# A change to a kernel

A Trainium2 kernel in raw Bass. Each change is traced through the code before it is run; then its result is given, and at the end why.

## The inputs

From the reference program:

~~~python
D_MODEL = 1024
BATCH = 1
SEQ = 512
DEPTH = 2
N_EVEN = (DEPTH + 1) // 2
N_ODD = DEPTH // 2
NSA_HEADS = 8
HEAD_DIM = 64
KV_GROUPS = 2
HEADS_PER_GROUP = NSA_HEADS // KV_GROUPS
N_BRANCH = 3
CMP_BLOCK = 32
CMP_STRIDE = 16
CMP_HIDDEN = 128
SEL_BLOCK = 64
SEL_TOPK = 8
WINDOW = 512
Q_BLOCK = 128
FORCE_BONUS = 1e4
NEG = -1e30
POOL_WIDTH = D_MODEL // 2
POOL_WINDOWS = (2, 4, 8, 16)
POOL_GROUPS = len(POOL_WINDOWS)
POOL_GROUP_DIM = POOL_WIDTH // POOL_GROUPS
NSA_WIDTH = NSA_HEADS * HEAD_DIM
KV_WIDTH = KV_GROUPS * HEAD_DIM
GATE_WIDTH = NSA_HEADS * N_BRANCH
IN_WIDTH = NSA_WIDTH + N_BRANCH * 2 * KV_WIDTH + GATE_WIDTH + POOL_WIDTH
MIX_WIDTH = NSA_WIDTH + POOL_WIDTH
CONV_WIDTH = 31
FFN_HIDDEN = -(-8 * D_MODEL // (3 * 256)) * 256
DEPTH_2 = 1
GLA_HEADS = 4
GLA_DK = 64
GLA_DV = 128
GLA_QK_DIM = GLA_HEADS * GLA_DK
GLA_V_DIM = GLA_HEADS * GLA_DV
GATE_RANK = 16
GATE_NORMALIZER = 16.0
CHUNK = 64
CONV_DIM = 512
CONV_WIDTH_2 = 3
IN_DIM = sum(IN_SPLITS)
def setup_inputs(seed=0):
    out = dict(first_inputs(seed))
    for name, value in second_inputs(seed + 1).items():
        if name != "x":
            out[name + "_2"] = value
    return out
def setup_inputs(seed=0):
    import zlib
    import numpy as np
    out = dict(_drawn_inputs(seed))
    spreads = {}
    factors = {'cmp_pos_k': 8.0,
     'conv_b_pw1': 3.768,
     'conv_ln_b': 4.489,
     'conv_b_pw2': 2.701,
     'b_gate_2': 3.8,
     'gn_g_2': 3.755,
     'ln3_g_2': 27.76}
    for name, (base, spread) in spreads.items():
        noise = np.random.default_rng([zlib.crc32(name.encode()), seed]).standard_normal(out[name].shape)
        drawn = base * np.exp(spread * noise) if base else spread * noise
        out[name] = __import__('jax').numpy.asarray(drawn.astype(out[name].dtype))
    for name, factor in factors.items():
        out[name] = (out[name] * factor).astype(out[name].dtype)
    return out
~~~

## The kernel

This version passes the check below. Parts that the changes do not touch are left out, as marked.

~~~python
from contextlib import ExitStack
import concourse.bass as bass
from concourse import mybir
F32 = mybir.dt.float32
F32R = mybir.dt.float32r
ALU = mybir.AluOpType
ACT = mybir.ActivationFunctionType
AXX = mybir.AxisListType.X
P = 128
S = 512
TB = S // P
D = 1024
KD = D // P
SLOT = 2048
NH, GR, HPG, DH = 8, 2, 4, 64
NCMP = 31
NCP = 32
FH = 2816
KF = FH // P
KHALF = KF // 2
IN1 = 1816
CONV = 31
CPAD = CONV - 1
PPAD = 16
CH = 64
NCH = S // CH
GH, GDK, GDV = 4, 64, 128
LEVELS = (32, 16, 8, 4, 2, 1)
PHASES = [
# ... lines 30 to 41 left out
NPANEL, NTILE = _n, _t
PARAMS = [("mix_norm", 16), ("ffn_norm", 16), ("final_norm", 8), ("ln1_g_2", 8), ("ln2_g_2", 8), ("ln3_g_2", 8),
          ("lnf_g_2", 8), ("pool_scale", 4), ("conv_b_pw1", 16), ("conv_b_dw", 8), ("conv_ln_g", 8),
          ("conv_ln_b", 8), ("conv_b_pw2", 8), ("b_gate_2", 2), ("gn_g_2", 1)]
COL = {}
# ... lines 47 to 54 left out
NORMS = [COL["mix_norm"], COL["ffn_norm"], COL["mix_norm"] + 8, COL["ffn_norm"] + 8, COL["final_norm"],
# ... lines 56 to 58 left out
OFF = {3: 0, 2: 512, 0: 896, 1: 1024}
class Chain:
    def __init__(self, eng, sem):
        self.eng, self.sem, self.base, self.j = eng, sem, 0, 0
    def link(self, ins):
        ins.then_inc(self.sem, 1)
        self.j += 1
        self.eng.wait_ge(self.sem, self.base + self.j)
    def loop(self, i, per):
        self.before = self.base + self.j
        self.base, self.j, self.per = i * per + self.before, 0, per
    def done(self, count):
        assert self.j == self.per, self.j
        self.base, self.j = self.before + count * self.per, 0
def program(nc, t):
    ctx = ExitStack()
    with ctx:
        def sb(name, shape, dt=F32):
            return ctx.enter_context(nc.sbuf_tensor(name, shape, dt))
        sems = {}
        def sem(name):
            if name not in sems:
                sems[name] = ctx.enter_context(nc.semaphore(name))
            return sems[name]
# ... lines 83 to 100 left out
        def region(parts):
            got = []
            with ExitStack() as r:
                for name, shape, dt in parts:
                    got.append(r.enter_context(nc.sbuf_tensor(name, shape, dt)))
            return got
# ... lines 107 to 142 left out
        ps = [ctx.enter_context(nc.psum_tensor(f"ps{i}", [P, S], F32)) for i in range(8)]
# ... lines 144 to 146 left out
        def bank(tile):
            return ps[tile % 4]
        block = ctx.enter_context(nc.Block())
        @block.sync
        def _(sp):
            def load(n, slot, halves):
                if not (isinstance(n, int) and n < 2):
                    sp.wait_ge(split_done, n - 1)
                for dst, src in halves:
                    sp.dma_start(dst, src).then_inc(raw_full[slot], 16)
            def slot8(s):
                return raw[:, s].rearrange("p (k j c) -> p k j c", k=KD, j=2)
            def cols256(w, c0, s):
                v = w.rearrange("(k p) n -> p k n", p=P)
                r = raw[:, s].rearrange("p (k c) -> p k c", k=KD)
                return [(r[:, 0:4, :], v[:, 0:4, c0]), (r[:, 4:8, :], v[:, 4:8, c0])]
            def pair(w, c0, c1, s):
                v = w.rearrange("(k p) n -> p k n", p=P)
                r = slot8(s)
                return [(r[:, :, 0, :], v[:, :, c0]), (r[:, :, 1, :], v[:, :, c1])]
            def straight(name, count, halves):
                for i in range(count):
                    n = N0[name] + i
                    load(n, n % 2, halves(i, n % 2))
            def looped(name, count, halves):
                with sp.Fori(0, count // 2) as i:
                    for j in range(2):
                        n = N0[name] + j
                        load(2 * i + n, n % 2, halves(2 * i + j, n % 2))
# ... lines 176 to 197 left out
            def ffn(up, dn, wg, wu, wd, off):
                looped(up, KF, lambda i, s: pair2(wg, bass.ds(i * 128, 128), wu, bass.ds(off + i * 128, 128), s))
                wdv = wd.rearrange("(h k p) n -> p h k n", p=P, h=2)
                r = [raw[:, s, 0:KHALF * P].rearrange("p (k c) -> p k c", k=KHALF) for s in range(2)]
                n = N0[dn]
                with sp.Fori(0, KD) as m:
                    for h in range(2):
                        s = (n + h) % 2
                        load(2 * m + n + h, s, [
                            (r[s][:, 0:6, :], wdv[:, h, 0:6, bass.ds(m * P, P)]),
                            (r[s][:, 6:KHALF, :], wdv[:, h, 6:KHALF, bass.ds(m * P, P)])])
            def pair2(wa, c0, wb, c1, s):
                r = slot8(s)
                return [(r[:, :, 0, :], wa.rearrange("(k p) n -> p k n", p=P)[:, :, c0]),
                        (r[:, :, 1, :], wb.rearrange("(k p) n -> p k n", p=P)[:, :, c1])]
            ffn("up1", "dn1", t["ffn_w_gate"][0], t["ffn_w_up"][0], t["ffn_w_down"][0], 0)
            w = t["conv_w_pw1"][0]
            looped("pw1", 8, lambda i, s: pair(w, bass.ds(i * 128, 128), bass.ds(i * 128 + D, 128), s))
            looped("pw2", 4, lambda i, s: cols256(t["conv_w_pw2"][0], bass.ds(i * 256, 256), s))
            ffn("up2", "dn2", t["ffn_w_gate"][1], t["ffn_w_up"][1], t["ffn_w_down"][1], 0)
            w2 = t["w_in_2"][0]
            straight("qk2", 2, lambda i, s: cols256(w2, bass.ds(256 * i, 256), s))
            straight("v2", 2, lambda i, s: cols256(w2, bass.ds(512 + 256 * i, 256), s))
            straight("g2", 2, lambda i, s: cols256(w2, bass.ds(1024 + 256 * i, 256), s))
            straight("glr", 1, lambda i, s: [
                (slot8(s)[:, a:a + 4, 0, 0:16], w2.rearrange("(k p) n -> p k n", p=P)[:, a:a + 4, 1536:1552])
                for a in (0, 4)])
            straight("cb2", 2, lambda i, s: cols256(w2, bass.ds(1552 + 256 * i, 256), s))
            looped("ccx", 4, lambda i, s: pair(w2, bass.ds(i * 128 + 2064, 128), bass.ds(i * 128 + 2576, 128), s))
            looped("mix2", 4, lambda i, s: cols256(t["w_out_2"][0], bass.ds(i * 256, 256), s))
            ffn("up3", "dn3", t["w_gate_upffn_2"][0], t["w_gate_upffn_2"][0], t["w_down_2"][0], FH)
            def ple(i, s):
                r = raw[:, s, 0:1280].rearrange("p (k c) -> p k c", c=P)
                return [(r[:, 0:8], t["w_ple_gate_2"][0].rearrange("(k p) n -> p k n", p=P)[:, :, bass.ds(i * P, P)]),
                        (r[:, 8:10], t["w_ple_proj_2"][0].rearrange("(k p) n -> p k n", p=P)[:, :, bass.ds(i * P, P)])]
# ... lines 233 to 238 left out
        def _(pool):
# ... lines 240 to 264 left out
            own = Chain(pool, sem("pool_seq"))
            def stage(u, r, g, first):
                if not first:
                    pool.wait_ge(sem("s_ready"), u - 1)
                    pool.wait_ge(sem("nmax_ready"), u - 1)
                h = slice(g * DH, (g + 1) * DH)
                own.link(pool.tensor_copy(slope_st[:, g:g + 1], slopes[:, bass.ds(r + g * HPG, 1)]))
                own.link(pool.tensor_copy(q_st[h, :], q_sb[h, bass.ds(r, 1), :]))
                pool.tensor_tensor(biast[:, g, :], dist[:, :], slope_st[:, g:g + 1].broadcast_to([P, S]), ALU.mult)\
                    .then_inc(sem("staged"), 1)
            def stage_rest(b):
                with pool.Fori(0, HPG - 1) as r:
                    own.loop(r, 2 * GR)
                    for g in range(GR):
                        stage(2 * r + (8 * b + g + 2), r + 1, g, False)
                    own.done(HPG - 1)
            pool.wait_ge(bank_free, T0["q"] + 8)
            for g in range(GR):
                stage(g, 0, g, True)
            for gi in range(4):
                pool.wait_ge(bank_free, T0["u"] + gi + 5)
                src, lo, w = up[:, gi], 0, 2 << gi
                for lev in range(gi + 1):
# ... lines 288 to 291 left out
                    src = dst
                pool.tensor_scalar(src[:, PPAD + w:], src[:, PPAD + w:], 1.0 / w, None, ALU.mult)
                own.link(pool.tensor_tensor(src[:, PPAD:PPAD + w], src[:, PPAD:PPAD + w], pinv[:, 0:w], ALU.mult))
                pool.tensor_tensor(up[:, gi, PPAD:], src[:, PPAD:], up[:, gi, PPAD:], ALU.subtract)\
# ... lines 296 to 298 left out
            for g in range(GR):
                stage(8 + g, 0, g, False)
            stage_rest(1)
            pool.wait_ge(bank_free, T0["qk2"] + 4)
# ... lines 303 to 312 left out
        def _(act):
            seq = Chain(act, sem("act_seq"))
            def hi(n, i=0):
                act.wait_ge(raw_full[n % 2], 32 * i + 32 * (n // 2 + 2))
                if n >= 2:
                    act.wait_ge(panel_done, 2 * i + (n - 1))
                act.activation(whi[:, n % 2], raw[:, n % 2], ACT.Copy).then_inc(hi_done, 1)
            def square(q, k, src, kk=None):
                if q or k >= 2:
                    act.wait_ge(sem("sq_added"), k + (8 * q - 1))
                act.activation(sq[:, (k if kk is None else kk) % 2], src, ACT.Square).then_inc(sem("sq_ready"), 1)
            def cast(dst, src, name, scale=1.0):
                act.activation(dst, src, ACT.Copy, scale=scale).then_inc(sem(name), 1)
            def gain(q, k):
                return par[:, bass.ds(NORMS[q] + k, 1)]
            def root(q):
                act.wait_ge(sem("sumsq"), q + 1)
                act.activation(rstd[:, :], ps[4][:, :], ACT.Sqrt, bias=(eps5 if q == LN else eps6)[:, :],
                               scale=1.0 / D).then_inc(sem("std_ready"), 1)
            hi(0)
            act.wait_ge(sem("consts_set"), 1)
            for k in range(2):
                act.wait_ge(sem("setup_copied"), k + 1)
                square(MIX, k, x[:, k])
            act.wait_ge(sem("setup_copied"), KD + 1)
            for k in range(KD):
                cast(act_hi[:, k], x[:, k], f"xhi{MIX}", gain(MIX, k))
                if k >= 2:
                    square(MIX, k, x[:, k])
            root(MIX)
            for name, count, _ in PHASES[:4]:
                for i in range(count):
                    hi(N0[name] + i + 1)
            hi(N0["gate"] + 1)
            act.wait_ge(bank_free, T0["gate"] + 5)
            act.activation(gsig, t1[0:24, 0], ACT.Sigmoid).then_inc(sem("gate_sig"), 1)
            for i in range(2):
                hi(N0["u"] + i + 1)
            for j, name in enumerate(("ck", "cv")):
                act.wait_ge(sem("cmp_set"), j + 1)
                if j:
                    act.wait_ge(panel_done, N0["cv"])
                cast(cmp_hi[:, :, :], cmpf[:, :, :], "cmp_hi")
                hi(N0[name] + 1)
                act.wait_ge(bank_free, T0[name] + 5)
                act.activation(ghid[:, j], t1[:, j, 0:62], ACT.Gelu_apprx_tanh).then_inc(sem("ghid_ready"), 1)
            act.wait_ge(sem("c_shifted"), 1)
            act.activation(s_sb[:, 0, 0:1024], s_sb[:, 0, 0:1024], ACT.Exp).then_inc(sem("c_exp"), 1)
            act.wait_ge(sem("c_pv"), 2)
            act.activation(acc[:, 1], ps[1][:, :], ACT.Copy)
            act.wait_ge(sem("c_pv"), 4)
            act.activation(acc[:, 3], ps[3][:, :], ACT.Copy).then_inc(sem("pt_a"), 1)
            def exps(u, g):
                act.wait_ge(sem("nmax_ready"), u + 1)
                for qb in range(TB):
                    w = (qb + 1) * P
                    e = s_sb[:, g, OFF[qb]:OFF[qb] + w]
                    ins = act.activation(e, e, ACT.Exp, bias=nmx[:, g, qb:qb + 1], accum_out=sm[:, g, qb:qb + 1])
                ins.then_inc(sem("p_ready"), 1)
            def copy_pt(u):
                act.wait_ge(sem("pt_ready"), 3 * u + 1)
                act.wait_ge(sem("pv_ready"), u + 1)
                act.activation(pt[:, 0:512], ps[6][:, :], ACT.Copy).then_inc(sem("pt_a"), 1)
                act.wait_ge(sem("pt_ready"), 3 * u + 3)
                act.activation(pt[:, 1024:1280], ps[6][:, 0:256], ACT.Copy).then_inc(sem("pt_a"), 1)
            for b in range(2):
                for g in range(GR):
                    exps(8 * b + g, g)
                with act.Fori(0, HPG - 1) as r:
                    for g in range(GR):
                        copy_pt(2 * r + (8 * b + g))
                        exps(2 * r + (8 * b + g + 2), g)
                for g in range(GR):
                    copy_pt(8 * b + 6 + g)
            for gi in range(4):
                act.wait_ge(sem("d_ready"), gi + 1)
                cast(act_hi[:, 4 + gi], up[:, gi, PPAD:], "d_hi")
            hi(N0["pool"] + 1)
            for k in range(4):
                act.wait_ge(sem("oT_ready"), k + 1)
                cast(act_hi[:, k], ps[4 + k][:, :], "o_hi")
            for gi in range(4):
                act.wait_ge(bank_free, T0["pool"] + gi + 5)
                cast(act_hi[:, 4 + gi], t1[:, gi % 2], "y_hi")
            def late(q, name, extra=None):
                for i in range(4):
                    hi(N0[name] + i + 1)
                    for k in (2 * i, 2 * i + 1):
                        act.wait_ge(bank_free, T0[name] + k + 5)
                        square(q, k, x[:, k])
                act.wait_ge(panel_done, N0[name] + 4)
                for k in range(KD):
                    cast(act_hi[:, k], x[:, k], f"xhi{q}", gain(q, k))
            late(FFN1, "mix")
            def ffn(f, q, up_, dn, qn):
                root(q)
                with act.Fori(0, KF // 2) as i:
                    for j in range(2):
                        hi(N0[up_] + j + 1, i)
                        act.wait_ge(bank_free, 4 * i + (T0[up_] + 2 * j + 5))
                        act.activation(t3[:, j], t1[:, j], ACT.Silu).then_inc(sem("silu_ready"), 1)
                        act.wait_ge(sem("hidden_set"), 2 * i + (KF * f + j + 1))
                        cast(hid_hi[:, bass.ds(2 * i + j, 1), :], t1[:, j], "hidden_hi")
                with act.Fori(0, 2) as i:
                    for j in range(4):
                        for h in range(2):
                            hi(N0[dn] + 2 * j + h + 1, 4 * i)
                        act.wait_ge(bank_free, 4 * i + (T0[dn] + j + 5))
                        square(qn, 4 * i + j, x[:, bass.ds(4 * i + j, 1), :], j)
                        if qn != FINAL:
                            cast(act_hi[:, bass.ds(4 * i + j, 1), :], x[:, bass.ds(4 * i + j, 1), :],
                                 f"xhi{qn}", gain(qn, 4 * i + j))
            ffn(0, FFN1, "up1", "dn1", CONVIN)
            root(CONVIN)
            with act.Fori(0, 4) as i:
                for j in range(2):
# ... lines 429 to 481 left out
            for h in range(GH):
                act.wait_ge(sem("go_sum"), h + 1)
                act.wait_ge(sem("go_rstd"), h) if h else None
                act.activation(t3[:, h % 2], ps[h][:, :], ACT.Sqrt, bias=eps6[:, :], scale=1.0 / GDV)\
                    .then_inc(sem("go_std"), 1)
# ... lines 487 to 497 left out
            def ple(i, j, more):
                if more:
                    hi(N0["ple"] + j + 1, i)
                act.wait_ge(bank_free, 4 * i + (T0["ple"] + 2 * j + 5))
                act.activation(t3[:, j], t1[:, j], ACT.Sigmoid).then_inc(sem("ple_sig"), 1)
                act.wait_ge(sem("ple_x"), 2 * i + (j + 1))
                square(OUT, 2 * i + j, x[:, bass.ds(2 * i + j, 1), :], j)
            with act.Fori(0, 3) as i:
                for j in range(2):
                    ple(i, j, True)
            ple(3, 0, True)
            ple(3, 1, False)
            root(OUT)
        @block.tensor
        def _(pe):
            def mm3(out, lhs, rhs, start, stop):
                pe.matmul(out, lhs[0], rhs[0], start=start, stop=False)
                pe.matmul(out, lhs[0], rhs[1], start=False, stop=False)
                return pe.matmul(out, lhs[1], rhs[0], start=False, stop=stop)
            def slot(n, k, width=256, c0=0):
                a = slice(k * width + c0, k * width + c0 + P)
                return whi[:, n % 2, a], wlo[:, n % 2, a]
            def act_k(k):
                return act_hi[:, k], act_lo[:, k]
            def tile(T, i4, lhs, rhs, ks, sig, start=True, stop=True, act_wait=None):
                if start:
                    pe.wait_ge(bank_free, i4 + (T + 1))
                for k in ks:
                    if act_wait:
                        pe.wait_ge(sem(act_wait), k + 1)
                    ins = mm3(bank(T)[:, :], lhs(k), rhs(k), start and k == ks[0], stop and k == ks[-1])
                ins.then_inc(sig, 1)
            def panel2(name, j, i=0, lhs=None, act_wait=None, after=None):
                n, T = N0[name] + j, T0[name] + 2 * j
                pe.wait_ge(split_done, 2 * i + (n + 1))
                for c in range(2):
                    f = lhs(n, c) if lhs else (lambda k: slot(n, k, 256, c * P))
                    tile(T + c, 4 * i, f, act_k, range(KD), panel_done if c else tile_done,
                         act_wait=act_wait if c == 0 else None)
                    if c == 0 and after:
                        after()
            def sumsq(q):
                pe.wait_ge(sem("sq_added"), 8 * q + 8)
                pe.matmul(ps[4][:, :], ones[:, :], sqacc[:, :], start=True, stop=True).then_inc(sem("sumsq"), 1)
            pe.wait_ge(sem("ident_in"), 16)
            pe.wait_ge(sem("x_in"), 16 * TB)
# ... lines 544 to 555 left out
            for i in range(2):
                panel2("q", i, act_wait=f"act{MIX}" if i == 0 else None,
                       after=(lambda: sumsq(MIX)) if i == 0 else None)
            panel2("kvc", 0)
            for br, name in enumerate(("kvs", "kvw")):
# ... lines 561 to 566 left out
            pe.wait_ge(split_done, n + 1)
            tile(T0["gate"], 0, lambda k: slot(n, k), act_k, range(KD), panel_done)
            panel2("u", 0)
            pe.wait_ge(sem("gate_sig"), 1)
            for b in range(TB):
                ins = pe.transpose(ps[7][:, b * 24:(b + 1) * 24], gsig[:, b * P:(b + 1) * P], ident[0:24, 0:24])
            ins.then_inc(sem("gT_ready"), 1)
            panel2("u", 1)
            for j, name in enumerate(("ck", "cv")):
                n, T = N0[name], T0[name]
                pe.wait_ge(split_done, n + 1)
                pe.wait_ge(sem("cmp_lo"), j + 1)
                pe.wait_ge(bank_free, T + 1)
                for k in range(16):
                    ins = mm3(bank(T)[:, 0:62], slot(n, k, P), (cmp_hi[:, k], cmp_lo[:, k]), k == 0, k == 15)
                ins.then_inc(panel_done, 1)
                pe.wait_ge(sem("ghid_ready"), j + 1)
                pe.wait_ge(sem("att_consts"), 16 * 7)
                if j == 0:
                    pe.matmul(ps[4][0:DH, 0:62], w2c[:, 0], ghid[:, 0], start=True, stop=True)\
                        .then_inc(sem("kcmp_ready"), 1)
                else:
                    for g in range(GR):
                        ins = pe.matmul(ps[5][0:NCMP, g * DH:(g + 1) * DH], ghid[:, 1, g * NCMP:(g + 1) * NCMP],
                                        w2c[:, 1], start=True, stop=True)
                    ins.then_inc(sem("vcmp_ready"), 1)
            pe.wait_ge(sem("kbd_ready"), 1)
            pe.wait_ge(sem("vbd_ready"), 1)
            pe.wait_ge(bank_free, T0["pool"] + 4)
            for b in range(TB):
                for r in range(HPG):
                    out = ps[b // 2][:, (b % 2) * 256:(b % 2 + 1) * 256].rearrange("p (g r n) -> p g r n", g=GR, r=HPG)
                    ins = pe.matmul(out[:, :, r, :], q_sb[:, r, b * P:(b + 1) * P], kbd[:, :],
                                    start=True, stop=True)
            ins.then_inc(sem("c_scores"), 1)
            pe.wait_ge(sem("c_probs"), 1)
            for g in range(GR):
                for b in range(TB):
                    ins = pe.transpose(ps[6 + g][:, b * P:(b + 1) * P],
                                       s_sb[:, 0, b * 256 + g * P:b * 256 + (g + 1) * P], ident[:, :])
            ins.then_inc(sem("c_pT"), 1)
            pe.wait_ge(sem("c_pT_copied"), 1)
            for b in range(TB):
                for g in range(GR):
                    ins = pe.matmul(ps[b][:, g * 256:(g + 1) * 256], pc_t[:, g, b * P:(b + 1) * P], vbd[:, g],
                                    start=True, stop=True)
                ins.then_inc(sem("c_pv"), 1)
            def scores(u, b, g):
                pe.wait_ge(sem("staged"), u + 1)
                h = slice(g * DH, (g + 1) * DH)
                for qb, bk, c in ((3, 0, 0), (2, 1, 0), (0, 1, 384), (1, 2, 0)):
                    ins = pe.matmul(ps[3 * g + bk][:, c:c + (qb + 1) * P], q_st[h, qb * P:(qb + 1) * P],
                                    k_sb[h, b, 0:(qb + 1) * P], start=True, stop=True)
                ins.then_inc(sem("s_ready"), 1)
            def output(u, b, g):
                def pT(kb, bk, c):
                    for qb in range(kb, TB):
                        o = OFF[qb] + kb * P
                        ins = pe.transpose(ps[bk][:, c + (qb - kb) * P:c + (qb - kb + 1) * P],
                                           s_sb[:, g, o:o + P], ident[:, :])
                    return ins
                pe.wait_ge(sem("p_ready"), u + 1)
                pe.wait_ge(sem("pt_a"), 2 * u + 1)
                pT(0, 6, 0).then_inc(sem("pt_ready"), 1)
                pe.wait_ge(sem("pv_out"), u + 1)
                pT(1, 7, 0)
                pT(3, 7, 384).then_inc(sem("pt_ready"), 1)
                pe.wait_ge(sem("pt_a"), 2 * u + 2)
                pT(2, 6, 0).then_inc(sem("pt_ready"), 1)
                pe.wait_ge(sem("pt_v"), u + 1)
                pe.wait_ge(sem("pt_a"), 2 * u + 3)
                start_of = {0: 0, 1: 512, 3: 896, 2: 1024}
                for qb in range(TB):
                    for kb in range(qb + 1):
                        o = start_of[kb] + (qb - kb) * P
                        ins = pe.matmul(ps[7][:, qb * DH:(qb + 1) * DH], pt[:, o:o + P],
                                        v_tm[:, b, kb, g * DH:(g + 1) * DH], start=kb == 0, stop=kb == qb)
                ins.then_inc(sem("pv_ready"), 1)
            pe.wait_ge(sem("c_done"), 1)
            pe.wait_ge(sem("pt_a"), 1)
            for b in range(2):
                for g in range(GR):
                    scores(8 * b + g, b, g)
                with pe.Fori(0, HPG - 1) as r:
                    for g in range(GR):
                        output(2 * r + (8 * b + g), b, g)
                        scores(2 * r + (8 * b + g + 2), b, g)
                for g in range(GR):
                    output(8 * b + 6 + g, b, g)
            n = N0["pool"]
            pe.wait_ge(split_done, n + 1)
            for gi in range(4):
                pe.wait_ge(sem("d_lo"), gi + 1)
                pe.wait_ge(bank_free, T0["pool"] + gi + 1)
                ins = mm3(bank(T0["pool"] + gi)[:, :], slot(n, gi, P), act_k(4 + gi), True, True)
            ins.then_inc(panel_done, 1)
            pe.wait_ge(sem("pv_out"), 17)
            for k in range(4):
                for b in range(TB):
                    ins = pe.transpose(ps[4 + k][:, b * P:(b + 1) * P], acc[:, b, k * P:(k + 1) * P], ident[:, :])
                ins.then_inc(sem("oT_ready"), 1)
            pe.wait_ge(sem("o_lo"), 4)
            pe.wait_ge(sem("y_lo"), 4)
            with pe.Fori(0, 2) as i:
                for j in range(2):
                    panel2("mix", j, i)
            def ffn(f, q, up_, dn):
                panel2(up_, 0, act_wait=f"act{q}", after=lambda: sumsq(q))
                panel2(up_, 1)
                with pe.Fori(1, KF // 2) as i:
                    for j in range(2):
                        panel2(up_, j, i)
                n, T = N0[dn], T0[dn]
                with pe.Fori(0, 2) as i:
                    for j in range(4):
                        for h in range(2):
                            m = n + 2 * j + h
                            pe.wait_ge(split_done, 8 * i + (m + 1))
                            pe.wait_ge(sem("hidden_lo"), KF * f + KHALF * (h + 1))
                            tile(T + j, 4 * i, lambda k: slot(m, k, P),
                                 lambda k: (hid_hi[:, h * KHALF + k], hid_lo[:, h * KHALF + k]),
                                 range(KHALF), panel_done, start=h == 0, stop=h == 1)
            ffn(0, FFN1, "up1", "dn1")
            panel2("pw1", 0, act_wait=f"act{CONVIN}", after=lambda: sumsq(CONVIN))
            panel2("pw1", 1)
            with pe.Fori(1, 4) as i:
                for j in range(2):
                    panel2("pw1", j, i)
            pe.wait_ge(sem("zsum_ready"), 1)
            pe.matmul(ps[5][:, :], ones[:, :], zsum[:, :], start=True, stop=True).then_inc(sem("zmean_ready"), 1)
            sumsq(LN)
            panel2("pw2", 0, act_wait="zlo")
# ... lines 699 to 703 left out
            sumsq(FINAL)
            panel2("qk2", 0, act_wait=f"act{GLAIN}", after=lambda: sumsq(GLAIN))
            panel2("qk2", 1)
            for name in ("v2", "g2"):
# ... lines 708 to 710 left out
            pe.wait_ge(split_done, n + 1)
            tile(T0["glr"], 0, lambda k: slot(n, k), act_k, range(KD), panel_done)
            pe.wait_ge(bank_free, T0["g2"] + 4)
            for w in range(TB):
# ... lines 715 to 721 left out
            for c in range(2):
                pe.wait_ge(sem("v2_copied"), c + 1)
                pe.matmul(ps[4 + c][:, :], wgu[:, c * P:(c + 1) * P], glr[:, :], start=True, stop=True)\
                    .then_inc(sem("logit_mm"), 1)
            with pe.Fori(0, 2) as i:
                for j in range(2):
                    panel2("ccx", j, i)
            def head(h):
                return slice((h % 2) * GDK, (h % 2 + 1) * GDK), h // 2, (h % 2) * 2 + h // 2
            pe.wait_ge(bank_free, T0["mix2"] + 4)
            for h in range(GH):
                part, c, a = head(h)
                for w in range(TB):
                    ins = pe.matmul(ps[a][:, w * P:(w + 1) * P], k2[part, c, w * P:(w + 1) * P],
                                    q2[part, c, w * P:(w + 1) * P], start=True, stop=True)
                ins.then_inc(sem("self_scores"), 1)
            for lev, m in enumerate(LEVELS):
# ... lines 739 to 743 left out
                for h in (0, 2, 1, 3):
                    part, c, a = head(h)
                    for w in range(TB):
                        o = c * S + w * P
                        right = qd[part, o:o + P].rearrange("p (b t) -> p b t", t=2 * m)[:, :, m:]
                        out = ps[4 + h % 2][:, (c * TB + w) * CH:(c * TB + w + 1) * CH]
                        ins = pe.matmul(out, kd[part, o:o + P], right, start=True, stop=True)
                    if c == 1:
                        ins.then_inc(sem("lev_scores"), 1)
# ... lines 753 to 760 left out
            for ch in range(NCH - 1):
# ... lines 762 to 764 left out
                for c in range(2):
                    ins = pe.matmul(ps[4 + ch % 4][:, c * 256:(c + 1) * 256], kdt[part, w, c, :],
                                    v2[part, w, c * 256:(c + 1) * 256], start=True, stop=True)
                ins.then_inc(sem("update_ready"), 1)
            pe.wait_ge(sem("state_set"), NCH - 1)
            for h in range(GH):
                part, c, a = head(h)
                for w in range(TB):
                    pe.matmul(ps[4 + h][:, w * P:(w + 1) * P], v2[:, w, h * GDV:(h + 1) * GDV],
                              at[:, a, w * P:(w + 1) * P], start=w == 0, stop=False, skip_group_check=True)
                for ch in range(1, NCH):
                    o = c * S + ch * CH
                    ins = pe.matmul(ps[4 + h][:, ch * CH:(ch + 1) * CH], state[part, c, ch, :], qe[part, o:o + CH],
                                    start=False, stop=ch == NCH - 1, skip_group_check=True)
                ins.then_inc(sem("go_ready"), 1)
            for h in range(GH):
                pe.wait_ge(sem("osq_ready"), h + 1)
                pe.matmul(ps[h][:, :], ones[:, :], osq, start=True, stop=True).then_inc(sem("go_sum"), 1)
            pe.wait_ge(sem("go_lo"), GH)
            pe.wait_ge(sem("yc_lo"), 4)
# ... lines 785 to 788 left out
            def ple(i, j, **kw):
                n, T = N0["ple"] + j, T0["ple"] + 2 * j
                pe.wait_ge(split_done, 2 * i + (n + 1))
                tile(T, 4 * i, lambda k: slot(n, k, P), act_k, range(KD), tile_done, act_wait=kw.get("act_wait"))
                if kw.get("act_wait"):
                    sumsq(PLE)
# ... lines 795 to 800 left out
                    pe.wait_ge(sem("pf_done"), 2)
                tile(T + 1, 4 * i, lambda k: slot(n, KD + k, P), lambda k: (pf_hi[:, k], pf_lo[:, k]), range(2),
                     panel_done)
            ple(0, 0, act_wait=f"act{PLE}")
# ... lines 805 to 820 left out
        def _(ve):
            seq = Chain(ve, sem("dve_seq"))
            def lo(n, i=0):
                ve.wait_ge(hi_done, 2 * i + (n + 1))
                ve.tensor_tensor(wlo[:, n % 2], raw[:, n % 2], whi[:, n % 2].bitcast(F32), ALU.subtract)\
                    .then_inc(split_done, 1)
            def first(name, j, i=0):
                ve.wait_ge(tile_done, 2 * i + (F0[name] + j + 1))
                return bank(T0[name] + 2 * j)
            def second(name, j, i=0):
                ve.wait_ge(panel_done, 2 * i + (N0[name] + j + 1))
                return bank(T0[name] + 2 * j + 1)
            def scaled(dst, src, parts=slice(0, P)):
                ve.tensor_tensor(dst, src[parts, :], rstd[parts, :], ALU.mult).then_inc(bank_free, 1)
            def add_square(q, k, kk=None):
                ve.wait_ge(sem("sq_ready"), k + (8 * q + 1))
                if q or k:
                    ve.wait_ge(sem("sq_added"), k + 8 * q)
                ve.tensor_tensor(sqacc[:, :], sqacc[:, :], sq[:, (k if kk is None else kk) % 2], ALU.add)\
                    .then_inc(sem("sq_added"), 1)
            def gain(q, k):
                return par[:, bass.ds(NORMS[q] + k, 1)]
            def low(dst, src, high, wait, count, sig, scale=None):
                ve.wait_ge(sem(wait), count)
                if scale is None:
                    ve.tensor_tensor(dst, src, high.bitcast(F32), ALU.subtract).then_inc(sem(sig), 1)
                else:
                    ve.scalar_tensor_tensor(out=dst, in0=src, scalar=scale, in1=high.bitcast(F32), op0=ALU.mult,
                                            op1=ALU.subtract).then_inc(sem(sig), 1)
            def low_norm(q, k):
                low(act_lo[:, k], x[:, k], act_hi[:, k], f"xhi{q}", k + 1, f"act{q}", gain(q, k))
            def inv(q):
                ve.wait_ge(sem("std_ready"), q + 1)
                ve.memset(sqacc[:, :], 0.0)
                seq.link(ve.reciprocal(rstd[:, :], rstd[:, :]))
# ... lines 856 to 871 left out
            for i in range(2):
# ... lines 873 to 875 left out
                for c in range(2):
                    src = (second if c else first)("q", i)
                    ve.scalar_tensor_tensor(out=q_sb[:, 2 * i + c], in0=src[:, :], scalar=DH ** -0.5, in1=rstd[:, :],
                                            op0=ALU.mult, op1=ALU.mult).then_inc(bank_free, 1)
            lo(N0["kvc"] + 1)
            for j in range(2):
                src = (second if j else first)("kvc", 0)
                scaled(kvc[:, j], src)
            ve.wait_ge(bank_free, T0["kvc"] + 6)
            def spread(j):
                for g in range(GR):
                    for odd in range(2):
                        ins = ve.tensor_copy(c2[odd * DH:(odd + 1) * DH, g, 0:S - odd],
                                             kvc[g * DH:(g + 1) * DH, j, odd:S])
                seq.link(ins)
            def blocks(j):
                pos = par[:, COL["cmp_pos_v" if j else "cmp_pos_k"]:][:, 0:16]
                for g in range(GR):
                    for h in range(2):
                        src = c2[:, g, 16 * h:16 * h + 16 * NCMP].rearrange("p (n l b) -> p l n b", l=8, b=2)[:, :, :, 0]
                        ins = ve.tensor_tensor(cmpf[:, 8 * h:8 * h + 8, g * NCMP:(g + 1) * NCMP], src,
                                               pos[:, 8 * h:8 * h + 8].unsqueeze(2).broadcast_to([P, 8, NCMP]),
                                               ALU.add)
                ins.then_inc(sem("cmp_set"), 1)
            spread(0)
            blocks(0)
            for br, name in enumerate(("kvs", "kvw")):
                lo(N0[name] + 1)
                scaled(k_sb[:, br], first(name, 0))
                src = second(name, 0)
                scaled(vf[:, br], src)
# ... lines 907 to 914 left out
            for c in range(2):
                scaled(up[:, c, PPAD:], (second if c else first)("u", 0))
            ve.wait_ge(sem("gT_ready"), 1)
            seq.link(ve.tensor_copy(g_tm[:, :, :].rearrange("p b c -> p (b c)"), ps[7][:, 0:TB * 24]))
            lo(N0["u"] + 2)
            for c in range(2):
                scaled(up[:, 2 + c, PPAD:], (second if c else first)("u", 1))
            low(cmp_lo[:, :, :], cmpf[:, :, :], cmp_hi[:, :, :], "cmp_hi", 1, "cmp_lo")
            spread(1)
# ... lines 924 to 949 left out
            def over(v):
                return v.unsqueeze(2).broadcast_to([P, 32, NCP])
            seq.link(ve.tensor_reduce(cmx[:, :], c3, AXX, ALU.max))
            ve.tensor_tensor(c3, c3, over(cmx[:, :]), ALU.subtract).then_inc(sem("c_shifted"), 1)
            ve.wait_ge(sem("c_exp"), 1)
            seq.link(ve.tensor_reduce(csm[:, :], c3, AXX, ALU.add))
            seq.link(ve.reciprocal(csm[:, :], csm[:, :]))
            for b in range(TB):
                ins = ve.tensor_tensor(csm[:, 8 * b:8 * b + 8], csm[:, 8 * b:8 * b + 8],
                                       g_tm[:, b, :].rearrange("p (h n) -> p h n", n=3)[:, :, 0], ALU.mult)
            seq.link(ins)
            seq.link(ve.tensor_tensor(c3, c3, over(csm[:, :]), ALU.mult))
            for b in range(TB):
                pb = s_sb[:, 0, b * 256:(b + 1) * 256].rearrange("p (h n) -> p h n", n=NCP)
                ins = ve.tensor_tensor(pb, pb, cvalid[:, b, :].unsqueeze(1).broadcast_to([P, 8, NCP]), ALU.mult)
            ins.then_inc(sem("c_probs"), 1)
            ve.wait_ge(sem("c_pT"), 1)
            for g in range(GR):
                ins = ve.tensor_copy(pc_t[:, g], ps[6 + g][:, :])
            ins.then_inc(sem("c_pT_copied"), 1)
            for b in (0, 2):
                ve.wait_ge(sem("c_pv"), b + 1)
                ins = ve.tensor_copy(acc[:, b], ps[b][:, :])
            ins.then_inc(sem("c_done"), 1)
            ve.wait_ge(sem("c_done"), 1)
            ve.wait_ge(sem("pt_a"), 1)
            def softmax(u, g):
                ve.wait_ge(sem("s_ready"), u + 1)
                ve.wait_ge(sem("staged"), u + 1)
                ve.memset(nmx[:, g, :], 0.0)
                for qb, bk, c in ((3, 0, 0), (2, 1, 0), (0, 1, 384), (1, 2, 0)):
                    w = (qb + 1) * P
                    ins = ve.tensor_tensor_reduce(s_sb[:, g, OFF[qb]:OFF[qb] + w], ps[3 * g + bk][:, c:c + w],
                                                  biast[:, g, S - w:S], 1.0, -3e38, ALU.add, ALU.max,
                                                  mx[:, g, qb:qb + 1])
                seq.link(ins)
                ve.tensor_scalar(nmx[:, g, :], mx[:, g, :], -1.0, None, ALU.mult).then_inc(sem("nmax_ready"), 1)
            def output(u, r, b, g):
                ve.wait_ge(sem("p_ready"), u + 1)
                seq.link(ve.reciprocal(rec[:, :], sm[:, g, :]))
                seq.link(ve.tensor_tensor(rg[:, :].unsqueeze(2), rec[:, :].unsqueeze(2),
                                          g_tm[:, :, bass.ds(3 * r + (12 * g + 1 + b), 1)], ALU.mult))
                ve.wait_ge(sem("pt_ready"), 3 * u + 2)
                ve.tensor_copy(pt[:, 512:1024], ps[7][:, :]).then_inc(sem("pt_v"), 1)
                ve.wait_ge(sem("pv_ready"), u + 2)
                seq.link(ve.tensor_tensor(otmp[:, :, :], ps[7][:, 0:TB * DH].rearrange("p (b d) -> p b d", b=TB),
                                          rg[:, :].unsqueeze(2).broadcast_to([P, TB, DH]), ALU.mult))
                o = acc[:, :, bass.ds(DH * r + g * HPG * DH, DH)]
                ve.tensor_tensor(o, o, otmp[:, :, :], ALU.add).then_inc(sem("pv_out"), 1)
                ve.wait_ge(sem("pv_out"), u + 2)
            for b in range(2):
                for g in range(GR):
                    softmax(8 * b + g, g)
                with ve.Fori(0, HPG - 1) as r:
                    seq.loop(r, 8)
                    for g in range(GR):
                        output(2 * r + (8 * b + g), r, b, g)
                        softmax(2 * r + (8 * b + g + 2), g)
                    seq.done(HPG - 1)
                for g in range(GR):
                    output(8 * b + 6 + g, HPG - 1, b, g)
            for gi in range(4):
                low(act_lo[:, 4 + gi], up[:, gi, PPAD:], act_hi[:, 4 + gi], "d_hi", gi + 1, "d_lo")
            lo(N0["pool"] + 1)
            for k in range(4):
                low(act_lo[:, k], ps[4 + k][:, :], act_hi[:, k], "o_hi", k + 1, "o_lo")
            ve.wait_ge(panel_done, N0["pool"] + 1)
            for gi in range(4):
                if gi >= 2:
                    ve.wait_ge(sem("y_hi"), gi - 1)
                ve.tensor_scalar(t1[:, gi % 2], bank(T0["pool"] + gi)[:, :],
                                 par[:, COL["pool_scale"] + gi:COL["pool_scale"] + gi + 1], None, ALU.mult)\
                    .then_inc(bank_free, 1)
                low(act_lo[:, 4 + gi], t1[:, gi % 2], act_hi[:, 4 + gi], "y_hi", gi + 1, "y_lo")
            def late(q, name, bias=None):
                for i in range(4):
                    lo(N0[name] + i + 1)
                    for c in range(2):
                        k = 2 * i + c
                        src = (second if c else first)(name, i)
                        if bias is None:
                            ve.tensor_tensor(x[:, k], x[:, k], src[:, :], ALU.add).then_inc(bank_free, 1)
                        else:
                            ve.scalar_tensor_tensor(out=x[:, k], in0=src[:, :], scalar=par[:, bias + k:bias + k + 1],
                                                    in1=x[:, k], op0=ALU.add, op1=ALU.add).then_inc(bank_free, 1)
# ... lines 1035 to 1038 left out
            def ffn(f, q, up_, dn, qn):
                inv(q)
                with ve.Fori(0, KF // 2) as i:
                    for j in range(2):
                        lo(N0[up_] + j + 1, i)
                        scaled(t1[:, j], first(up_, j, i))
                        scaled(t2[:, j], second(up_, j, i))
                        ve.wait_ge(sem("silu_ready"), 2 * i + (KF * f + j + 1))
# ... lines 1047 to 1070 left out
            with ve.Fori(0, 4) as i:
                seq.loop(i, 2 * CONV)
                for j in range(2):
                    m = 2 * i + j
                    lo(N0["pw1"] + j + 1, i)
                    seq.link(ve.tensor_copy(wtap[:, j].unsqueeze(2), taps_of[:, :, bass.ds(m, 1)]))
                    scaled(t1[:, j], first("pw1", j, i))
                    scaled(t2[:, j], second("pw1", j, i))
                    ve.wait_ge(sem("glu_sig"), 2 * i + (j + 1))
# ... lines 1080 to 1102 left out
            ve.wait_ge(sem("zmean_ready"), 1)
            seq.link(ve.tensor_scalar(mean[:, :], ps[5][:, :], 1.0 / D, None, ALU.mult))
            for k in range(KD):
                ve.tensor_tensor(zc[:, k], zc[:, k], mean[:, :], ALU.subtract).then_inc(sem("ln_centered"), 1)
# ... lines 1107 to 1129 left out
            for i, dst in enumerate((q2, k2)):
# ... lines 1131 to 1133 left out
                for c in range(2):
                    src = (second if c else first)("qk2", i)
                    ve.scalar_tensor_tensor(out=dst[:, c], in0=src[:, :], scalar=1.0 if i else GDK ** -0.5,
                                            in1=rstd[:, :], op0=ALU.mult, op1=ALU.mult).then_inc(bank_free, 1)
            for name, dst in (("v2", v2f), ("g2", gs)):
                for i in range(2):
                    lo(N0[name] + i + 1)
                    for c in range(2):
                        scaled(dst[:, 2 * i + c], (second if c else first)(name, i))
            lo(N0["glr"] + 1)
            ve.wait_ge(panel_done, N0["glr"] + 1)
# ... lines 1145 to 1148 left out
            for i in range(2):
                lo(N0["cb2"] + i + 1)
                for c in range(2):
                    scaled(cbt[:, 2 * i + c], (second if c else first)("cb2", i))
            for c in range(2):
                ve.wait_ge(sem("logit_mm"), c + 1)
                ve.tensor_scalar(la[:, c * S:(c + 1) * S], ps[4 + c][:, :],
                                 par[:, COL["b_gate_2"] + c:COL["b_gate_2"] + c + 1], None, ALU.add)\
                    .then_inc(sem("logit_ready"), 1)
            ve.wait_ge(sem("gla_set"), 3)
            for i in range(4):
                lo(N0["ccx"] + i + 1)
                scaled(t1[:, i % 2], first("ccx", i))
                scaled(t2[:, i % 2], second("ccx", i))
                ve.wait_ge(bank_free, T0["ccx"] + 2 * i + 6)
# ... lines 1164 to 1250 left out
            def ple(i, j, more):
                if more:
                    lo(N0["ple"] + j + 1, i)
                scaled(t1[:, j], first("ple", j, i))
                src = second("ple", j, i)
                ve.wait_ge(sem("ple_sig"), 2 * i + (j + 1))
                ve.tensor_tensor(t2[:, j], src[:, :], t3[:, j], ALU.mult).then_inc(bank_free, 1)
                ve.wait_ge(bank_free, 4 * i + (T0["ple"] + 2 * j + 6))
                xk = x[:, bass.ds(2 * i + j, 1), :]
                ve.tensor_tensor(xk, xk, t2[:, j], ALU.add).then_inc(sem("ple_x"), 1)
                add_square(OUT, 2 * i + j, j)
# ... lines 1262 to 1274 left out
_CONSTS = ["ident", "dist", "slopes", "cbias", "cvalid", "pinv", "glm"]
_INS = ["x", "mix_norm", "ffn_norm", "nsa_w_in", "cmp_pos_k", "cmp_pos_v", "cmp_k_w1", "cmp_k_w2", "cmp_v_w1",
# ... lines 1277 to 1305 left out
def kernel(**inputs):
# ... lines 1307 to 1312 left out
    for name in _INS + _CONSTS:
        a = _np.ascontiguousarray(consts[name] if name in consts else inputs[name])
        arrays[f"in_{name}_dram"] = a
        tensors[name] = nc.dram_tensor(f"in_{name}_dram", a.shape, mybir.dt.from_np(a.dtype), kind="ExternalInput").ap()
    tensors["out"] = nc.dram_tensor("out_0_dram", (1, S, D), F32, kind="ExternalOutput").ap()
# ... lines 1318 to 1321 left out
~~~

## The check

Each version is built for the chip and then run in the instruction-level simulator with its race detector on. The run must end, and the outputs must be finite and agree with the reference within bounds. A version can fail by a data race, a semaphore race, a deadlock, NaN or inf, wrong values, a read of memory that it has not written, or a refusal by the build. The simulator fills memory that was never written with NaN and refuses most reads of bytes that still belong to an earlier tile.

## Change 1, to the kernel above

~~~diff
--- before.py
+++ after.py
@@ -369,21 +369,21 @@
                     e = s_sb[:, g, OFF[qb]:OFF[qb] + w]
                     ins = act.activation(e, e, ACT.Exp, bias=nmx[:, g, qb:qb + 1], accum_out=sm[:, g, qb:qb + 1])
                 ins.then_inc(sem("p_ready"), 1)
-            def copy_pt(u):
+            def copy_pt(u, g):
                 act.wait_ge(sem("pt_ready"), 3 * u + 1)
                 act.wait_ge(sem("pv_ready"), u + 1)
                 act.activation(pt[:, 0:512], ps[6][:, :], ACT.Copy).then_inc(sem("pt_a"), 1)
-                act.wait_ge(sem("pt_ready"), 3 * u + 3)
-                act.activation(pt[:, 1024:1280], ps[6][:, 0:256], ACT.Copy).then_inc(sem("pt_a"), 1)
+                act.wait_ge(sem("pt_ready"), 3 * u + 2)
+                act.activation(pt[:, 1024:1280], ps[3 * g + 2][:, 256:512], ACT.Copy).then_inc(sem("pt_a"), 1)
             for b in range(2):
                 for g in range(GR):
                     exps(8 * b + g, g)
                 with act.Fori(0, HPG - 1) as r:
                     for g in range(GR):
-                        copy_pt(2 * r + (8 * b + g))
+                        copy_pt(2 * r + (8 * b + g), g)
                         exps(2 * r + (8 * b + g + 2), g)
                 for g in range(GR):
-                    copy_pt(8 * b + 6 + g)
+                    copy_pt(8 * b + 6 + g, g)
             for gi in range(4):
                 act.wait_ge(sem("d_ready"), gi + 1)
                 cast(act_hi[:, 4 + gi], up[:, gi, PPAD:], "d_hi")
@@ -611,14 +611,16 @@
                     ins = pe.matmul(ps[b][:, g * 256:(g + 1) * 256], pc_t[:, g, b * P:(b + 1) * P], vbd[:, g],
                                     start=True, stop=True)
                 ins.then_inc(sem("c_pv"), 1)
-            def scores(u, b, g):
+            def scores(u, b, g, first=False):
                 pe.wait_ge(sem("staged"), u + 1)
                 h = slice(g * DH, (g + 1) * DH)
                 for qb, bk, c in ((3, 0, 0), (2, 1, 0), (0, 1, 384), (1, 2, 0)):
+                    if qb == 1 and not first:
+                        pe.wait_ge(sem("pt_a"), 2 * u - 1)
                     ins = pe.matmul(ps[3 * g + bk][:, c:c + (qb + 1) * P], q_st[h, qb * P:(qb + 1) * P],
                                     k_sb[h, b, 0:(qb + 1) * P], start=True, stop=True)
                 ins.then_inc(sem("s_ready"), 1)
-            def output(u, b, g):
+            def output(u, b, g, then=None):
                 def pT(kb, bk, c):
                     for qb in range(kb, TB):
                         o = OFF[qb] + kb * P
@@ -628,11 +630,12 @@
                 pe.wait_ge(sem("p_ready"), u + 1)
                 pe.wait_ge(sem("pt_a"), 2 * u + 1)
                 pT(0, 6, 0).then_inc(sem("pt_ready"), 1)
+                pT(2, 3 * g + 2, 256).then_inc(sem("pt_ready"), 1)
                 pe.wait_ge(sem("pv_out"), u + 1)
                 pT(1, 7, 0)
                 pT(3, 7, 384).then_inc(sem("pt_ready"), 1)
-                pe.wait_ge(sem("pt_a"), 2 * u + 2)
-                pT(2, 6, 0).then_inc(sem("pt_ready"), 1)
+                if then:
+                    then()
                 pe.wait_ge(sem("pt_v"), u + 1)
                 pe.wait_ge(sem("pt_a"), 2 * u + 3)
                 start_of = {0: 0, 1: 512, 3: 896, 2: 1024}
@@ -646,11 +649,10 @@
             pe.wait_ge(sem("pt_a"), 1)
             for b in range(2):
                 for g in range(GR):
-                    scores(8 * b + g, b, g)
+                    scores(8 * b + g, b, g, True)
                 with pe.Fori(0, HPG - 1) as r:
                     for g in range(GR):
-                        output(2 * r + (8 * b + g), b, g)
-                        scores(2 * r + (8 * b + g + 2), b, g)
+                        output(2 * r + (8 * b + g), b, g, lambda: scores(2 * r + (8 * b + g + 2), b, g))
                 for g in range(GR):
                     output(8 * b + 6 + g, b, g)
             n = N0["pool"]
@@ -989,7 +991,7 @@
                 seq.link(ve.reciprocal(rec[:, :], sm[:, g, :]))
                 seq.link(ve.tensor_tensor(rg[:, :].unsqueeze(2), rec[:, :].unsqueeze(2),
                                           g_tm[:, :, bass.ds(3 * r + (12 * g + 1 + b), 1)], ALU.mult))
-                ve.wait_ge(sem("pt_ready"), 3 * u + 2)
+                ve.wait_ge(sem("pt_ready"), 3 * u + 3)
                 ve.tensor_copy(pt[:, 512:1024], ps[7][:, :]).then_inc(sem("pt_v"), 1)
                 ve.wait_ge(sem("pv_ready"), u + 2)
                 seq.link(ve.tensor_tensor(otmp[:, :, :], ps[7][:, 0:TB * DH].rearrange("p (b d) -> p b d", b=TB),
~~~

### Trace

1. The diff, hunk by hunk.
- ACT `copy_pt(u, g)`: the second copy waits `pt_ready` 3u+2 instead of 3u+3, and reads `ps[3g+2][:, 256:512]` instead of `ps[6][:, 0:256]`. Three call sites pass g.
- PE `scores`: gets `first`; when it is false, a wait `pt_a >= 2u-1` precedes the qb=1 matmul into bank 3g+2.
- PE `output`: pT(2) moves up beside pT(0) and targets bank 3g+2, column 256. The `pt_a >= 2u+2` wait is dropped, and `then()` runs after pT(3).
- PE loop: the first two scores of each b pass True; scores(u+2) now runs inside output(u).
- DVE `output`: the copy of bank 7 waits `pt_ready` 3u+3 instead of 3u+2.

2. Shapes of the moved transpose. For kb=2, qb is 2 and 3, so the columns are 256..383 and 384..511 of a 512-column bank. ACT copies 256 columns to `pt[:, 1024:1280]`. The PV matmul reads kb=2 at `1024 + (qb-2)*128`, giving 1024 and 1152. Layout and width agree. The bank is 2 for g=0 and 5 for g=1. The Trainium skill's PSUM page lets ScalarE read PSUM and TensorE write it, so the operands are legal.

3. Renumbered `pt_ready`. PE gives three increments per u, in program order: pT(0) makes 3u+1, pT(2) makes 3u+2, pT(3) makes 3u+3. For u=0: 1, 2, 3; u=5: 16, 17, 18; u=15: 46, 47, 48. ACT waits 3u+1 for bank 6 and 3u+2 for bank 3g+2. DVE waits 3u+3 for bank 7, and the pT(1) before it is covered by the same value. All increments come from TensorE, whose matmuls complete in order per the Trainium skill's TensorE page. No wait can be met by the wrong increment.

4. Can pT(2) overwrite scores still being read in bank 3g+2? Scores(u) for qb=1 sit in columns 0:256 and are read by DVE in softmax(u). `seq.link(ins)` follows the four reduces and then comes `nmax_ready`; `exps(u)` waits on it and increments `p_ready`; PE waits `p_ready >= u+1` before pT(0) and pT(2). The reading has ended, so there is neither overwriting nor a bank conflict with DVE. softmax(u+1), which may be running on DVE, uses the other g's three banks.

5. Can scores(u+2) overwrite bank 3g+2 while ACT copies from it? `pt_a` is 1 after the compressed part; copy_pt(u) takes it to 2u+2 and 2u+3. The added wait in scores(u') with u'=u+2 is 2(u+2)-1 = 2u+3. For u'=2: 3, both copies of u=0. For u'=3: 5, those of u=1. For u'=7: 13, those of u=5. The value is exact and covers the second copy. For `first=True`, u=0 and 1 have no earlier pT(2) in that bank; they follow `c_done` and `pt_a >= 1`, as before. For u=8 and 9, PE has already passed `pt_a >= 17` in output(7), which covers copy_pt(6) and copy_pt(7). Closed.

6. Banks 3g and 3g+1, written earlier by scores(u+2). The reader is softmax(u), complete by `p_ready >= u+1` as in step 4. ACT may be reading bank 6 or 3g+2 and DVE bank 7; none is 3g or 3g+1. No conflict.

7. Staged operands. scores(u+2) waits `staged >= u+3`. Pool's stage(u+2) waits `s_ready >= u+1` and `nmax_ready >= u+1`, so it needs only scores(u) and softmax(u). Neither depends on the PV matmuls of u. stage(u+4) rewrites `q_st[h]` and `biast[g]` only after `s_ready` and `nmax_ready` reach u+3. `s_ready` sits on the last score matmul, so the new wait inside scores does not expose `q_st`.

8. Does an earlier scores(u+2) let softmax(u+2) overwrite `s_sb[:, g]` under the transposes of u? DVE runs output(u) before softmax(u+2), and output(u) now waits `pt_ready >= 3u+3`, past all transposes of u. The ACT exps(u+2) comes after `nmax_ready` u+3. `sm[:, g]` was read by the linked reciprocal before softmax(u+2). Closed by the changed wait and DVE order.

9. Removed wait `pt_a >= 2u+2`. It protected bank 6 from pT(2) while ACT read pT(0). pT(2) no longer goes to bank 6. pT(0) of the next u still waits `pt_a >= 2(u+1)+1 = 2u+3`. PV(u) still waits `pt_v >= u+1` and `pt_a >= 2u+3`. The `pt` buffer itself is guarded by ACT's `pv_ready >= u+1`; DVE's wait of u+2 for the PV of u implies an initial increment, which lies in left-out lines (the same offset as `pv_out`), and it is untouched.

10. Could PE hang on the wait placed mid-output? At u=0: PE has issued pT(0), pT(2), pT(1), pT(3), then waits `staged >= 3` and `pt_a >= 3`. ACT needs exps(1) first, which needs softmax(1), whose scores were issued before the loop; then `pt_ready` 1 and 2, already given, and `pv_ready >= 1`. It finishes without PE. In general copy_pt(u) sits behind exps(u+1), which needs softmax(u+1); that sits behind DVE output(u-1), which needs PV(u-1) of PE, issued earlier, and scores(u+1), issued inside output(u-1). pT(1) needs `pv_out` u+1 from the same DVE output(u-1). The chain only points back. At the last trip, scores(7) in output(5) waits 13, which copy_pt(5) gives. Outputs 6, 7, 14 and 15 have no `then`.

11. Written bits and row tiles. pT(2) may clear the bits of bank 3g+2, but scores(u) there were complete single matmuls and already read; scores(u+2) is again `start=True` and nothing accumulates in that bank. The two row shapes (K=64 scores, K=128 transposes) meet in this bank only with the `p_ready` or `pt_a` wait between them, so the PSUM page's row-tile warning does not bite.

12. Python side. The lambda is called at once in the same iteration, so r, g and b are current. `2 * u - 1` on a loop expression is the arithmetic already used by `3 * u + 1` and Pool's `u - 1`.

13. After the phase, the pool tiles and `ps[4 + k]` transposes reuse banks 2 and 5. PE passed `pt_a >= 33` in output(15), so the last ACT reads of both are over.

14. Weighing: no fault was met. The riskiest new access is the qb=1 score matmul of u+2 into bank 3g+2 while ACT may be copying columns 256:512; `pe.wait_ge(sem("pt_a"), 2 * u - 1)` closes it exactly. The forecast is that the version passes.

Verdict before the run: it passes the check (chance of passing: 93 in 100).

### Result

The version passed the check.

## Why change 1 passed

A near version failed with a data race:

~~~text
PsumBankConflict: PSUM bank conflict (core 0): Activation READ(ps2) and the earlier PE WRITE(ps2) both use PSUM bank 2, partitions 0-31, and nothing orders them: the earlier instruction is PE instruction #562 and engine Activation is only synchronized with PE instructions through #554.
Prior Instruction I-2759 :  PE Matmult out=[dt.float32@ps2_set:[[512, 128], [1, 256]]] in=[dt.float32@k_sb_set:[[1024, 64], [1, 256]], dt.float32@q_st_set+128:[[512, 64], [1, 128]]] start_tensor_calc=True stop_tensor_calc=True tile_size=(64, 128) tile_position=(0, 0)  update:S[s_ready]++1
[cut]
~~~

From that version to this one:

~~~diff
--- before.py
+++ after.py
@@ -612,8 +612,10 @@
                                     start=True, stop=True)
                 ins.then_inc(sem("c_pv"), 1)
-            def scores(u, b, g):
+            def scores(u, b, g, first=False):
                 pe.wait_ge(sem("staged"), u + 1)
                 h = slice(g * DH, (g + 1) * DH)
                 for qb, bk, c in ((3, 0, 0), (2, 1, 0), (0, 1, 384), (1, 2, 0)):
+                    if qb == 1 and not first:
+                        pe.wait_ge(sem("pt_a"), 2 * u - 1)
                     ins = pe.matmul(ps[3 * g + bk][:, c:c + (qb + 1) * P], q_st[h, qb * P:(qb + 1) * P],
                                     k_sb[h, b, 0:(qb + 1) * P], start=True, stop=True)
@@ -648,5 +650,5 @@
             for b in range(2):
                 for g in range(GR):
-                    scores(8 * b + g, b, g)
+                    scores(8 * b + g, b, g, True)
                 with pe.Fori(0, HPG - 1) as r:
                     for g in range(GR):
~~~

The riskiest place is bank `3 * g + 2`. pT(2) now writes its columns 256:512, ACT copies them out, and the qb=1 scores of u+2 are issued inside `output(u)`, possibly before that copy. `pe.wait_ge(sem("pt_a"), 2 * u - 1)` keeps this right: with u+2 in place of u it waits 2u+3, the value reached by the second copy of `copy_pt(u)` after the initial 1.

The near version lacked exactly this wait. Its message names ACT reading ps2 against an earlier PE write of 256 columns of ps2 from `k_sb` and `q_st`, which is the qb=1 score matmul. ACT waits only for `pt_ready` 3u+2, which precedes that matmul, so nothing ordered the two. The columns differ (0:256 against 256:512), but the rule goes by bank and partitions: the message says so, and the Trainium skill's PSUM page says the same of bank and quadrant.

In the other direction, `p_ready >= u+1` puts pT(2) after softmax(u) has read the bank. The first two scores of each b need no new wait: u=0, 1 have no earlier pT(2), and u=8, 9 follow `pt_a >= 17` in output(7).

On a chip. No chip run of this version is shown, and a pass in the simulator leaves that open.

The trace in hindsight. The forecast was right. Step 5 decided it: 3 for u'=2, 5 for u'=3 and 13 for u'=7 recount correctly, each equal to the second copy of two units earlier. One false count: step 1 says "Three call sites pass g"; the diff changes two, one in the `Fori` and one after it. Nothing later uses that count. Step 9 took the initial increments of `pv_ready` and `pv_out` from left-out lines, inferred from the u+2 waits. Step 10's doubt about a hang is settled in the simulator by the pass.

To carry over. When a transpose is moved into the unused columns of a bank that later matmuls rewrite, check that the next write to any column of that bank waits for the copy-out, with the semaphore value worked out for the unit that did the copy.
